# A change to a kernel

A Trainium2 kernel in Tile. Each change is traced through the code before it is run; then its result is given, and at the end why.

## The inputs

From the reference program:

~~~python
D_MODEL = 1024
BATCH = 1
SEQ = 512
DEPTH = 1
GRID_W = 64
CTX_LEN = 256
D_A = D_MODEL
HEAD_A = 64
H_A = D_A // HEAD_A
R_W = 64
R_A = 64
R_G = 128
SHIFT_W = 3
GN_EPS = 64e-5
D_B = D_MODEL
CHUNK = 128
G_B = 8
C_B = D_B // G_B
N_EXP = 16
CAP_FACTOR = 2
D_FF = 2 * D_MODEL
N_RWKV = 3 * D_A + 2 * R_W + 2 * R_A + R_G
N_IN = N_RWKV + 2 * D_B + 2 * D_MODEL
ALPHA = (2 * DEPTH) ** 0.25
BETA = (8 * DEPTH) ** -0.25
LN_EPS = 1e-5
kernel_name = "hybrid_rwkv7_gmlp_ecmoe_diffusion_block"
_first_inputs = setup_inputs
_narrow_inputs = setup_inputs
~~~

The reference program's inputs, by name, type and shape:

~~~text
x: float32 [1, 512, 1024]
c: float32 [1, 1024]
ctx: float32 [1, 256, 1024]
c_ctx: float32 [1024]
ada_w: float32 [1, 1024, 6144]
ada_b: float32 [1, 6144]
w_in: float32 [1, 1024, 7552]
shift_conv: float32 [1, 3, 3456]
w0: float32 [1, 2, 1024]
w2: float32 [1, 2, 64, 1024]
a0: float32 [1, 2, 1024]
a2: float32 [1, 2, 64, 1024]
g2: float32 [1, 128, 1024]
k_k: float32 [1, 1024]
k_a: float32 [1, 1024]
r_k: float32 [1, 16, 64]
lnx_g: float32 [1, 1024]
lnx_b: float32 [1, 1024]
sgu_ln_g: float32 [1, 1024]
sgu_ln_b: float32 [1, 1024]
sgu_w: float32 [1, 8, 128, 128]
sgu_b: float32 [1, 8, 128]
w_branch_a: float32 [1, 1024, 1024]
w_branch_b: float32 [1, 1024, 1024]
w_out: float32 [1, 1024, 1024]
ln1_g: float32 [1, 1024]
ln1_b: float32 [1, 1024]
router_w: float32 [1, 1024, 16]
exp_w1: float32 [1, 16, 1024, 2048]
exp_w3: float32 [1, 16, 1024, 2048]
exp_w2: float32 [1, 16, 2048, 1024]
ln2_g: float32 [1, 1024]
ln2_b: float32 [1, 1024]
~~~

## The kernel

This version passes the check below. Parts that the changes do not touch are left out, as marked.

~~~python
from contextlib import ExitStack
import concourse.bass as bass
import concourse.tile as tile
from concourse import mybir
from concourse._compat import with_exitstack
F32 = mybir.dt.float32
F32R = mybir.dt.float32r
I32 = mybir.dt.int32
AF = mybir.ActivationFunctionType
OP = mybir.AluOpType
AX = mybir.AxisListType
PSUM = bass.MemoryType.PSUM
DRAM = bass.MemoryType.DRAM
D = 1024
KT = 8
TL = 512
TC = 256
TT = TL + TC
C = 64
NCX = TC // C
NCL = TL // C
NC = NCX + NCL
NE = 16
ALPHA = 2.0 ** 0.25
# ... lines 25 to 36 stand in the diff
@with_exitstack
def block_kernel(es: ExitStack, tc, x, ctx, cT, ada_w, ada_b, pc, rows, w_ch, w_vs, w2, a2, g2, sgu_w,
                 wba, wbb, w_out, rw, e1, e3, e2, out):
    nc = tc.nc
    V, S, G, PE, SY = nc.vector, nc.scalar, nc.gpsimd, nc.tensor, nc.sync
    cp = es.enter_context(tc.tile_pool(name="const", bufs=1))
    sm = es.enter_context(tc.tile_pool(name="small", bufs=2))
    keep = es.enter_context(tc.tile_pool(name="keep", bufs=1))
    big_cm = tc.tile_pool(name="big", bufs=1)
    big = big_cm.__enter__()
    pp = es.enter_context(tc.tile_pool(name="ps", bufs=8, space=PSUM))
    dp = es.enter_context(tc.tile_pool(name="dr", bufs=1, space=DRAM))
# ... lines 49 to 53 left out
    def T(shape, name="t", dt=F32):
        return big.tile(shape, dt, name=nm(name), tag="big", bufs=NBIG)
    def K(shape, name="t", dt=F32):
        return keep.tile(shape, dt, name=nm(name), tag="keep", bufs=NKEEP)
    def P(name="p"):
        return pp.tile([128, 512], F32, name=nm(name), tag="ps")
    def mm(o, l, r, start=True, stop=True):
        PE.matmul(o, l, r, start=start, stop=stop, skip_group_check=True)
    def mm3(o, l, r, start, stop):
        mm(o, l[0], r[0], start, False)
        mm(o, l[0], r[1], False, False)
        mm(o, l[1], r[0], False, stop)
    cTt = cp.tile([128, KT, 2], F32, name="cTt")
    SY.dma_start(cTt, cT)
    pcol = cp.tile([128, NPC], F32, name="pcol")
    SY.dma_start(pcol, pc)
    def col(name, i):
        j = PC[name] + i
        return pcol[:, j:j + 1]
    jp = T([128, 128], "jp", I32)
    G.iota(jp, pattern=[[1, 128]], base=0, channel_multiplier=-1)
    ident = cp.tile([128, 128], F32, name="ident")
    V.tensor_scalar(ident, jp, 0.0, None, op0=OP.is_equal)
# ... lines 77 to 82 left out
    for h in (0, 64):
        G.iota(jd[h:h + 64], pattern=[[1, 64]], base=0, channel_multiplier=-1)
        G.iota(js[h:h + 64], pattern=[[1, 64]], base=0, channel_multiplier=1)
# ... lines 86 to 88 left out
    V.tensor_scalar(mS, jd, 0.0, None, op0=OP.is_gt)
    V.tensor_scalar(mF, jd, 0.0, None, op0=OP.is_ge)
    V.tensor_scalar(mR, js, 63.0, None, op0=OP.is_lt)
    rmask = T([128, TT], "rmask")
    G.memset(rmask, 1.0)
    G.memset(rmask[:, ::C], 0.0)
    iotas = cp.tile([128, 64], F32, name="iotas")
    G.iota(iotas, pattern=[[1, 64]], base=1, channel_multiplier=0, allow_small_or_imprecise_dtypes=True)
# ... lines 97 to 99 left out
    V.tensor_scalar(hka, hka, 0.5, None, op0=OP.mult)
    V.tensor_scalar(omka, pcol[:, PC["k_a"]:PC["k_a"] + 8], -1.0, 1.0, op0=OP.mult, op1=OP.add)
# ... lines 102 to 105 left out
    def rstd(v, n, eps, scale=1.0):
# ... lines 107 to 109 left out
        V.tensor_scalar(a, v, scale, eps, op0=OP.mult, op1=OP.add)
        V.tensor_scalar(t.bitcast(I32), a.bitcast(I32), 1, None, op0=OP.logical_shift_right)
# ... lines 112 to 176 left out
    for i in range(6):
        xt = T([128, D], "x")
        SY.dma_start(xt, ctx[i * 128:(i + 1) * 128, :] if i < 2 else x[(i - 2) * 128:(i - 1) * 128, :])
        xts.append(xt)
    def ada_load(n):
        ws = []
        for q in range(4):
            w = T([128, 2, 512], "adaw")
            SY.dma_start(w, ada_w[:, 2 * q:2 * q + 2, n * 512:(n + 1) * 512])
            ws.append(w)
        return ws
    def ada_chunk(ws):
        p = P("ada")
        for k in range(KT):
            g = k % 4
            mm(p[32 * g:32 * g + 32, :], sP[:, k, :], ws[k // 2][:, k % 2, :], start=(k < 4), stop=(k >= 4))
        a = T([128, 512], "adao")
        S.activation(a, p, AF.Copy)
# ... lines 195 to 199 left out
    for i in range(6):
        V.tensor_scalar(xts[i], xts[i], mv6[:, i, 0:1], r6[:, i:i + 1], op0=OP.subtract, op1=OP.mult)
    def ada_cols(n):
        a = ada_chunk(aw.pop(n))
# ... lines 204 to 208 left out
        V.tensor_reduce(dst, p.rearrange("p (b g m) -> p b m g", b=4, g=4)[:, :, 0:2, :], AX.X, OP.add)
        V.tensor_tensor(dst, dst, adab_col[:, which, b0:b0 + 4, None].to_broadcast([128, 4, 2]), OP.add)
        if which == 1:
            V.tensor_scalar(dst, dst, 1.0, None, op0=OP.add)
# ... lines 213 to 222 left out
    plain, zi, late = {}, {}, {"row": [], "wi": 0}
    na = 0
    for t, j in UNITS:
        zi[t, j] = len(wsrc)
        wsrc.append((wbb[j] if t == "b" else w_ch[{"u": 27, "s": 43, "a": 35}[t] + j]).rearrange("p k n -> p (k n)"))
        plain[len(wsrc)] = lambda w, k=na: ada_part(k, w)
        wsrc.append(ada_w[:, na % 8, 2048 + (na // 8) * 1024:3072 + (na // 8) * 1024])
        na += 1
    zw = WStream(wsrc, ahead=2, pre=2, plain=plain)
    zw.load_to(3)
    w2p, a2p = [], []
    for d in range(2):
        for lst, src, nme in ((w2p, w2, "w2p"), (a2p, a2, "a2p")):
            t = T([128, D], nme)
            for h in (0, 64):
                SY.dma_start(t[h:h + 64, :], src[d])
            lst.append(t)
    hL = [[K([128, 2, TL], "hL", F32R) for _ in range(4)] for _ in range(2)]
    hC = [[K([128, 4, TC], "hC", F32R) for _ in range(2)] for _ in range(2)]
    def hl(k):
        return hL[0][k // 2][:, k % 2, :], hL[1][k // 2][:, k % 2, :]
    def hc(k):
        return hC[0][k // 4][:, k % 4, :], hC[1][k // 4][:, k % 4, :]
    def pair_w(lst):
        for d in range(2):
            t = lst[d]
            lst[d] = w = K([128, D], "wp", F32R)
            S.activation(w, t, AF.Copy)
# ... lines 251 to 266 stand in the diff
            ada_cols(k // 4)
            ada_cols(k // 4 + 2)
            if k:
                zw.step()
        for (dst, i0, n, j) in ((hl(k), 2, 4, 0), (hc(k), 0, 2, 1)):
            p = P("ht")
            w = n * 128
            for i in range(n):
                PE.transpose(p[:, i * 128:i * 128 + 128], xts[i0 + i][:, k * 128:k * 128 + 128], ident)
            t = T([128, TL], "hf")
            V.tensor_scalar(t[:, :w], p[:, :w], md[:, 1, k, j:j + 1], md[:, 0, k, j:j + 1], op0=OP.mult, op1=OP.add)
            S.activation(dst[0], t[:, :w], AF.Copy)
            G.tensor_tensor(dst[1], t[:, :w], dst[0].bitcast(F32), OP.subtract)
    def zmm(w, want_ctx):
# ... lines 281 to 283 left out
        for k in range(KT):
            st, sp = k == 0, k == KT - 1
            hh, hlo = hl(k)
            mm(pl, wh[:, k, :], hh, st, False)
            mm(pl, wh[:, k, :], hlo, False, False)
            if want_ctx:
                ch_, cl = hc(k)
                mm(pc_[:, :TC], wh[:, k, :], ch_, st, False)
                mm(pc_[:, :TC], wh[:, k, :], cl, False, False)
                mm(pc_[:, :TC], wl[:, k, :], ch_, False, sp)
            mm(pl, wl[:, k, :], hh, False, sp)
        return pl, pc_
    def shifted(n, want_ctx, name):
        return shift_in(n, zmm(zw.get(n), want_ctx), name)
    def shift_in(n, ps, name):
# ... lines 299 to 301 left out
        o = T([128, TT if want_ctx else TL], name)
        w0c, w1c, w2c = (col("shift", i * 27 + t) for i in range(3))
        parts = [x for x in ((pc_, 0, TC), (pl, TC if want_ctx else 0, TL)) if x[0] is not None]
        for (pz, off, n) in parts:
            S.activation(o[:, off:off + n], pz[:, :n], AF.Identity, scale=w1c)
        for (pz, off, n) in parts:
            V.scalar_tensor_tensor(o[:, off + 1:off + n], pz[:, 0:n - 1], w0c, o[:, off + 1:off + n],
                                   op0=OP.mult, op1=OP.add)
            V.scalar_tensor_tensor(o[:, off:off + n - 1], pz[:, 1:n], w2c, o[:, off:off + n - 1],
                                   op0=OP.mult, op1=OP.add)
# ... lines 312 to 318 left out
    sdg = cp.tile([128, TL], F32, name="sdg")
# ... lines 320 to 324 left out
    Vd = [dp.tile([TT, D], F32, name=f"Vd{d}") for d in range(2)]
    Bd = dp.tile([KT, 128, TL], F32, name="Bd")
    spills = []
    def flush():
        for a, b in spills:
            SY.dma_start(a, b)
# ... lines 331 to 333 left out
    def both(l, r):
        p1, p2 = P("b1"), P("b2")
        mm(p1, l, r[:, TC:TT])
        mm(p2[:, :TC], l, r[:, 0:TC])
        return ((p2[:, :TC], slice(0, TC)), (p1, slice(TC, TT)))
    st_ = {}
    def z_k(ct, part):
        if part == 0:
            st_[ct] = {"ps": zmm(zw.get(3 + 3 * ct), True)}
        else:
            st_[ct]["k"] = shift_in(3 + 3 * ct, st_[ct].pop("ps"), "kt")
    def z_sq(ct):
        s = st_[ct]
        s["sq"] = T([128, TT], "sq")
        S.activation(s["sq"], s["k"], AF.Square, scale=col("k_k", ct))
    def z_v(ct, part=0):
        st_[ct]["v"] = shifted(5 + 3 * ct, True, "vt")
    def z_r(ct):
        st_[ct]["r"] = shifted(4 + 3 * ct, False, "rt")
    def prep_a(ct, d):
        s = st_[ct]
        cs = slice(ct * 128, ct * 128 + 128)
        p2 = P("b2")
# ... lines 357 to 366 stand in the diff
        for o, p, q, bias in s.pop(("ev", d)):
            t = s[o, d] = T([128, TT], o)
            S.activation(t[:, TC:], p, AF.Tanh, scale=0.5, bias=bias)
            S.activation(t[:, :TC], q, AF.Tanh, scale=0.5, bias=bias)
    def rev(ap, d):
        return ap[:, ::-1] if d else ap
    def prep_scan(ct, d):
        s = st_[ct]
        a, sg = s["a", d], s["g", d]
        V.tensor_scalar(sg, sg, 1.0, None, op0=OP.add)
        L = s["L", d] = T([128, TT], "L")
        V.tensor_tensor_scan(L, rmask, rev(sg, d), 0.0, OP.mult, OP.add)
        kd = s["kd", d] = T([128, TT], "kd")
        S.activation(kd, a, AF.Identity, scale=col("k_a", ct), bias=omka[:, ct:ct + 1])
        Ge = s["Ge", d] = T([128, NC, C + 1], "Ge")
        G.memset(Ge[:, :, 0:1], 1.0)
        S.activation(Ge[:, :, 1:], ch(L), AF.Exp, scale=-0.5 * DEC)
        S.activation(L, L, AF.Exp, scale=0.5 * DEC)
        S.activation(gC[:, d, :, ct], Ge[:, :, C], AF.Copy)
# ... lines 386 to 388 left out
    def prep_akk(ct, d):
        s = st_[ct]
        V.scalar_tensor_tensor(s["a", d], s["a", d], 1.0, s["sq"], op0=OP.add, op1=OP.mult)
    def prep_ro(ct, d):
# ... lines 393 to 399 left out
        spills.append((Rd_[d, ct], ro))
    def prep_rk(ct):
        s = st_[ct]
        s["rk"] = T([128, TL], "rk")
        V.scalar_tensor_tensor(s["rk"], s["r"], col("r_k", ct), s["kd", 0][:, TC:], op0=OP.mult, op1=OP.mult)
    def prep_sg(ct, d):
        s = st_[ct]
        kd, sg = s.pop(("kd", d)), s.pop(("g", d))
        V.tensor_mul(sg, s["L", d], rev(kd, d))
        for e in range(2):
            h = slice(e * 64, e * 64 + 64)
            spills.append((Xd_[d, ct, h, :, 1 - e, :], ch(sg)[h]))
    def prep_al(ct, d):
        s = st_[ct]
        kk, Ge = s["sq"], s.pop(("Ge", d))
        al = T([128, NC, C], "al")
        V.tensor_mul(al, Ge[:, :, 0:C], ch(kk) if d == 0 else ch(kk)[:, ::-1, ::-1])
        spills.append((Ad_[d, ct], al))
    def prep_L(ct, d):
        s = st_[ct]
        L, a = s.pop(("L", d)), s.pop(("a", d))
        V.scalar_tensor_tensor(L, L, 0.5, rev(a, d), op0=OP.mult, op1=OP.mult)
        for e in range(2):
            h = slice(e * 64, e * 64 + 64)
            spills.append((Xd_[d, ct, h, :, e, :], ch(L)[h]))
    def prep_k(ct):
# ... lines 426 to 429 left out
        S.activation(rs, rs, AF.Exp, scale=-0.5)
    def prep_kk(ct):
        s = st_[ct]
        V.scalar_tensor_tensor(s["sq"], s["k"], col("k_k", ct), s["sq"], op0=OP.mult, op1=OP.mult)
    def prep_v(ct):
        s = st_[ct]
        cs = slice(ct * 128, ct * 128 + 128)
        for d, src in enumerate((s["v"], s.pop("vr"))):
            vs = T([128, 6, 128], "vs")
            for lo, n in ((0, 4), (4, 2)):
                p = P("vT")
                for i in range(n):
                    t0 = (lo + i) * 128
                    PE.transpose(p[:, i * 128:i * 128 + 128], src[:, t0:t0 + 128], ident)
                S.activation(vs[:, lo:lo + n, :], p[:, :n * 128].rearrange("p (a b) -> p a b", a=n), AF.Copy)
            spills.append((Vd[d][:, cs].rearrange("(a p) n -> p a n", p=128), vs))
    def prep_bonus(ct):
        s = st_[ct]
        pb = P("bon")
        mm(pb, bones, s["rk"])
        bo = T([128, TL], "bo")
        V.tensor_mul(bo, pb, s["v"][:, TC:])
        spills.append((Bd[ct], bo))
    vg = []
    def z_vs(n, i):
        if n == 0:
            vg.append(T([128, D], "vg"))
# ... lines 457 to 461 left out
        S.activation(vg[i][:, n * 512:n * 512 + 512], p, AF.Gelu)
    def prep_vr(ct):
        s = st_[ct]
        s["vr"] = T([128, TT], "vr")
        S.activation(s["vr"].rearrange("p (a b) -> p a b", b=128),
                     s["v"].rearrange("p (a b) -> p a b", b=128)[:, :, ::-1], AF.Copy)
# ... lines 468 to 478 left out
    Mo = dp.tile([4, 128, D], F32, name="Mo")
    ones = cp.tile([128, 128], F32, name="ones")
    G.memset(ones, 1.0)
    def ada_begin(wi):
        a = late["a", wi] = T([128, D], "adacc")
        G.memset(a, 0.0)
        SY.dma_start(a[0:1, :], ada_b[2 * wi:2 * wi + 2, :].rearrange("a n -> (a n)")[None, :])
    def ada_part(k, w):
        wi, k = divmod(k, 8)
        a = late["a", wi]
        V.scalar_tensor_tensor(a, w, sC[:, k:k + 1], a, op0=OP.mult, op1=OP.add)
# ... lines 490 to 496 stand in the diff
            z_k(ct, 0)
            if ct:
                prep_d1(ct - 1)
            else:
                zw.step()
            zw.step()
            z_k(ct, 1)
            if ct:
# ... lines 505 to 512 left out
            zw.step()
# ... lines 514 to 524 left out
            zw.step()
            if ct > KT - 3:
                zw.step()
# ... lines 528 to 530 left out
        st_["ws"] = [zw.get(ZV + q) for q in range(4)]
        zw.eng = G
        z_vs(0, 0)
        zw.step()
# ... lines 535 to 538 left out
        zw.step()
        z_vs(0, 2)
        zw.step()
        z_vs(0, 3)
        ada_begin(0)
        zw.pre = 2
        st_["ws"] = [zw.get(ZV + 4 + q) for q in range(4)]
    for i in range(4):
        z_vs(1, i)
    st_.pop("ws")
# ... lines 549 to 563 left out
    def halves(e):
        return (slice(0, 64), slice(64, 128)) if e == 0 else (slice(64, 128), slice(0, 64))
# ... lines 566 to 583 left out
    def prep(si, d):
# ... lines 585 to 588 left out
        for b in range(2):
            p = P("sc").rearrange("p (c e n) -> p c e n", c=4, e=2)
            for q in range(4):
                ct = 4 * b + q
                mm(p[:, q], xx[:, ct].rearrange("p s n -> p (s n)"), al[:, :, ct, :])
            cc = slice(4 * b, 4 * b + 4)
            for e in range(2):
                own, oth = halves(e)
                S.activation(ap[own, cc, :], p[own, :, e, :], AF.Copy)
            for e in range(2):
                own, oth = halves(e)
                V.tensor_tensor(al[oth, e, cc, :], p[oth, :, e, :],
                                mS[oth, None, :].to_broadcast([64, 4, C]), OP.mult)
    def wave_out(si):
        w, s = divmod(si, 2)
        av = AP_[si].rearrange("p d c i -> p (d c) i")
        for e in range(2):
            for h in range(2):
                r0 = e * 64 + h * 32
                SY.dma_start(Asd[w, h, s, e].rearrange("d c j i -> j (d c) i"), av[r0:r0 + 32, :, h * 32:h * 32 + 32])
    gens, waves = [], []
    def pump(n):
        while n > 0 and gens:
            if next(gens[0][1], None) is None:
                gens.pop(0)
            n -= 1
    def rank1(Dt, X, j):
        m, n = j + 1, 31 - j
        tv = tmpi[:, :m * n].rearrange("p (m i) -> p m i", m=m)
        V.tensor_tensor(tv, Dt[:, j, None, j + 1:].to_broadcast([128, m, n]),
                        X[:, 0:m, j:j + 1].to_broadcast([128, m, n]), OP.mult)
        V.tensor_tensor(X[:, 0:m, j + 1:], X[:, 0:m, j + 1:], tv, OP.subtract)
    def wave(w):
        Dt = T([128, 32, 32], "Dt")
        SY.dma_start(Dt, Asd[w].rearrange("h s e d c j i -> (h s e d c) j i"))
        X = T([128, 32, 32], "Xt")
        G.memset(X, 0.0)
        G.memset(X.rearrange("p a b -> p (a b)")[:, ::33], 1.0)
# ... lines 627 to 630 left out
        gens.append((w, gen()))
        waves.append((w, Dt, X))
    def wave_done():
        w, Dt, X = waves.pop(0)
        V.tensor_copy(Dt[0:64], X[0:64].rearrange("p m i -> p i m"))
        SY.dma_start(Xpd[w].rearrange("s e d c m i -> (s e d c) m i"), Dt[0:64])
        SY.dma_start(Xsd[w].rearrange("h s e d c m i -> (h s e d c) m i"), X)
    st_tp = {}
    def wave_in(si):
        w, s = divmod(si, 2)
        tp, x1 = st_tp["tp", si % 4], st_tp["x1", si % 2]
        TP[si], X1[si] = tp, x1
        tv = tp.rearrange("p d c i -> p (d c) i")
        for e in range(2):
            SY.dma_start(x1[e * 64:e * 64 + 32, e].rearrange("p d c i -> p (d c) i"),
                         Xpd[w, s, e].rearrange("d c m i -> m (d c) i"))
        for e in range(2):
            for h in range(2):
                r0 = e * 64 + h * 32
                SY.dma_start(tv[r0:r0 + 32, :, h * 32:h * 32 + 32], Xsd[w, h, s, e].rearrange("d c m i -> m (d c) i"))
    def static_pair(b):
        for i in (2 * b, 2 * b + 1):
            st_tp["tp", i] = K([128, 2, KT, C], "tp")
            V.memset(st_tp["tp", i], 0.0)
            if b == 0:
                st_tp["x1", i] = K([128, 2, 2, KT, 32], "x1")
                G.memset(st_tp["x1", i], 0.0)
    def statics(_):
# ... lines 659 to 665 stand in the diff
            for d in range(2):
                ro = st_tp["ro", d, b] = K([128, 2, KT, C], "ro")
                for e in range(2):
                    G.memset(ro[halves(e)[1], e], 0.0)
    def row(i, mk=None):
        t = (mk or T)([128, D], "row")
        SY.dma_start(t, rows[i:i + 1, :].to_broadcast([128, D]))
        return t
# ... lines 674 to 680 stand in the diff
            p = P("adr")
            mm(p, ones, a[:, hs])
            S.activation(m[:, hs], p, AF.Identity, bias=1.0 if wi == 2 else 0.0)
        spills.append((Mo[wi], m))
    def level(si):
        ap, x1, o1 = AP_.pop(si), X1.pop(si), st_tp["o1"]
        for d in range(2):
            p = P("l1")
            pv = p[:, :256].rearrange("p (c n) -> p c n", n=32)
            for ct in range(KT):
                for e in range(2):
                    r0 = e * 64 + 32
                    mm(pv[r0:r0 + 32, ct], ap[:, d, ct, 32:64], x1[:, e, d, ct, :])
            for e in range(2):
                r0 = e * 64 + 32
                S.activation(o1[r0:r0 + 32, e, d], pv[r0:r0 + 32], AF.Copy, scale=-1.0)
    def level2(si):
        tp, o1 = TP[si], st_tp["o1"]
        for d in range(2):
            p = P("l2")
            pv = p[:, :256].rearrange("p (c n) -> p c n", n=32)
            for ct in range(KT):
                for e in range(2):
                    mm(pv[e * 64:e * 64 + 32, ct], o1[:, e, d, ct, :], tp[:, d, ct, 32:64])
            for e in range(2):
                r0 = e * 64
                S.activation(tp[r0:r0 + 32, d, :, 32:64], pv[r0:r0 + 32], AF.Copy)
    def vload(dst, si, d):
        lat, c = cidx(si, d)
        t0 = (TC if lat else 0) + (c ^ d) * C
        src = Vd[d][t0:t0 + C, :].rearrange("t (c e n) -> t c e n", c=KT, e=2)
        SY.dma_start(dst[64:128, 0], src[:, :, 0, :])
        SY.dma_start(dst[0:64, 1], src[:, :, 1, :])
# ... lines 714 to 722 left out
    def ro_load(si):
        for d in range(2):
            lat, c = cidx(si, d)
            if lat:
                ro = RO[si, d] = st_tp["ro", d, si % 2]
                for e in range(2):
                    own, oth = halves(e)
                    SY.dma_start(ro[own, e], Rd_[d, :, own, c, :].rearrange("c p n -> p c n"))
    def keys_t(si):
        for d in range(2):
            bk = BK[si, d] = T([128, KT, 2, C], "bk")
            xx = XX[si, d]
            for b in range(2):
# ... lines 736 to 738 left out
                S.activation(bk[:, 4 * b:4 * b + 4], p.rearrange("p (c e n) -> p c e n", c=4, e=2), AF.Copy)
    yt = [None] * 4
    QS = {}
    def zed(si, d):
        al, sv, zn = AL.pop((si, d)), SV[si, d], st_tp["zn", d]
        zp = P("zp").rearrange("p (c n) -> p c n", c=KT)
        for ct in range(KT):
            for e in range(2):
                mm(zp[halves(e)[0], ct], al[:, e, ct, :], sv[:, e, ct, :])
        S.activation(zn[0:64, 0], zp[0:64], AF.Copy, scale=-1.0)
        S.activation(zn[64:128, 1], zp[64:128], AF.Copy, scale=-1.0)
    def you(si, d):
        tp, uv, zn = TP[si][:, d], UV[si, d], st_tp["zn", d]
        up = P("up").rearrange("p (c n) -> p c n", c=KT)
        for ct in range(KT):
            for e in range(2):
                mm(up[halves(e)[0], ct], tp[:, ct, :], zn[:, e, ct, :])
        S.activation(uv[0:64, 0], up[0:64], AF.Copy)
        S.activation(uv[64:128, 1], up[64:128], AF.Copy)
    def state(si, d):
        bk, sv, uv, svn = BK.pop((si, d)), SV[si, d], UV[si, d], SV[si + 1, d]
        u = uidx(si, d)
        sp = P("sp").rearrange("p (c n) -> p c n", c=KT)
        for ct in range(KT):
            for e in range(2):
                mm(sp[halves(e)[0], ct], bk[:, ct, e, :], uv[:, e, ct, :])
        for e in range(2):
            own, _ = halves(e)
            V.tensor_tensor(svn[own, e], sp[own], sv[own, e], OP.add)
            V.tensor_tensor(svn[own, e], svn[own, e], gC[own, d, u, :, None].to_broadcast([64, KT, C]), OP.mult)
    def query(si, d):
        xx, ro = XX.pop((si, d)), RO[si, d]
        qs = QS[si, d] = T([128, 2, KT, C], "qs")
        mq = mR if d else mF
        for b in range(2):
            p = P("qs").rearrange("p (c e n) -> p e c n", c=4, e=2)
            for q in range(4):
                ct = 4 * b + q
                mm(p[:, :, q], xx[:, ct].rearrange("p s n -> p (s n)"), ro[:, :, ct, :])
            for e in range(2):
                V.tensor_tensor(qs[:, e, 4 * b:4 * b + 4, :], p[:, e], mq[:, None, :].to_broadcast([128, 4, C]), OP.mult)
    def why(si):
        got = []
        for d in range(2):
            lat, c = cidx(si, d)
            tt = c // 2
            if yt[tt] is None:
                yt[tt] = K([128, D], "y")
            got.append((RO.pop((si, d)), QS.pop((si, d)), SV.pop((si, d)), UV.pop((si, d)), yt[tt],
                        slice((c % 2) * 64, (c % 2) * 64 + 64), (c < NCL // 2) == (d == 0)))
        for b in range(2):
            ps = [P("yp") for _ in range(2)]
            for q in range(4):
                ct = 4 * b + q
                for e in range(2):
                    cs = slice(q * 128 + e * 64, q * 128 + e * 64 + 64)
                    for p, (ro, qs, sv, uv, _, hs, _) in zip(ps, got):
                        mm(p[hs, cs], ro[:, e, ct, :], sv[:, e, ct, :], start=True, stop=False)
                    for p, (ro, qs, sv, uv, _, hs, _) in zip(ps, got):
                        mm(p[hs, cs], qs[:, e, ct, :], uv[:, e, ct, :], start=False, stop=True)
            for p, (ro, qs, sv, uv, y, hs, first) in zip(ps, got):
                dst = y[hs, b * 512:b * 512 + 512]
                if first:
# ... lines 802 to 811 stand in the diff
        ug[g] = T([128, TL], "u")
        S.activation(ug[g], pl, AF.Gelu)
    def u_s(g):
        p = P("sgu")
# ... lines 816 to 823 stand in the diff
            ysH.append(K([128, 2, TL], "ysH", F32R))
            ysL.append(K([128, 2, TL], "ysL", F32R))
        H, L = ysH[g // 2][:, g % 2, :], ysL[g // 2][:, g % 2, :]
        S.activation(H, u, AF.Copy)
        V.tensor_tensor(L, u, H.bitcast(F32), OP.subtract)
    def gate_s(j):
        pl, _ = zmm(zw.get(zi["s", j]), False)
        gg_[j] = T([128, TL], "gs")
        S.activation(gg_[j], pl, AF.Sigmoid)
    def mul(gs, p, j):
        V.tensor_mul(gs, gs, p)
        spills.append((Md[j], gs))
    def gate_b(j):
        wh, wl = (t.rearrange("p (k n) -> p k n", k=KT) for t in zw.get(zi["b", j]))
# ... lines 838 to 840 left out
        late_mul.append((gg_.pop(j), p, j))
    def gate_a(j):
        pl, _ = zmm(zw.get(zi["a", j]), False)
        ga = T([128, TL], "ga")
        S.activation(ga, pl, AF.Sigmoid)
        spills.append((Gd[j], ga))
    def prep_one(s):
        for d in range(2):
            prep(s, d)
            if s in DROP:
                XX.pop((s, d))
# ... lines 852 to 891 left out
    run = {"u": u_z, "s": gate_s, "b": gate_b, "a": gate_a}
    zw.pre = 2
    zw.ahead = 3
    zw.eng = V
    with tc.manual_schedule():
        hook("u", -1)
        mv4 = cp.tile([128, 4, 2], F32, name="mv4")
        for i in range(4):
            ln_stats(vg[i], mv4[:, i, :])
# ... lines 901 to 914 stand in the diff
                while lag:
                    u_s(lag.pop(0))
            hook(t, j)
            while len(late_mul) > (t == "b"):
# ... lines 919 to 927 stand in the diff
        for e in range(2):
            V.memset(SV[0, d][halves(e)[0], e], 0.0)
    PLAN = (
        "K0 V0 a4.0 r a4.1 o4 t S1 z0.0 X0 R4 z0.1 y0.0 y0.1 s0.0 s0.1 p8 a5.0 a5.1 z1.1 o5 v2 U1 V1 K1 X1 p2 "
        "i2 i3 S2 z1.0 y1.0 y1.1 s1.0 s1.1 U2 V2 p8 K2 X2 S3 z2.0 z2.1 y2.0 y2.1 s2.0 s2.1 p8 U3 V3 K3 X3 S4 "
        "z3.0 z3.1 p8 l6 F2 y3.0 y3.1 D2 i4 s3.0 s3.1 a6.0 l7 a6.1 o6 i5 U4 V4 K4 X4 S5 z4.0 z4.1 q4.0 q4.1 "
        "a7.0 a7.1 o7 v3 R5 y4.0 s4.0 y4.1 s4.1 p8 w4 p4 U5 V5 K5 X5 p4 S6 z5.0 z5.1 p4 q5.0 q5.1 p8 l8 F3 R6 "
        "y5.0 y5.1 D3 i6 i7 s5.0 a8.0 a8.1 s5.1 o8 w5 l9 U6 V6 K6 X6 S7 z6.1 q6.0 q6.1 z6.0 a9.0 a9.1 o9 v4 "
        "R7 y6.0 y6.1 s6.0 s6.1 p8 w6 p4 U7 V7 K7 X7 p4 S8 z7.0 z7.1 p4 q7.0 q7.1 p8 l10 F4 R8 y7.0 y7.1 D4 "
        "i8 i9 s7.0 s7.1 a10.0 a10.1 o10 w7 l11 U8 V8 K8 X8 S9 z8.0 z8.1 q8.0 q8.1 a11.0 a11.1 o11 v5 R9 y8.0 "
        "y8.1 s8.0 s8.1 p8 w8 p4 U9 V9 K9 X9 p2 S10 z9.0 z9.1 q9.1 p4 q9.0 p8 F5 R10 y9.0 y9.1 D5 i10 i11 "
# ... lines 939 to 947 left out
    OPS = {
        "z": zed, "q": query, "y": you, "s": state, "w": why, "a": prep, "p": pump, "l": prep_load, "o": wave_out,
        "v": wave, "F": finish_wave, "D": lambda w: wave_done(), "i": wave_in, "R": ro_load, "U": uv_load, "S": sv_load,
        "V": level, "K": keys_t, "X": level2, "t": static_pair, "r": statics_ro,
# ... lines 952 to 963 left out
    def gnorm(half):
# ... lines 965 to 967 left out
        for o in range(2):
            V.tensor_reduce(mu[:, o], yv[o], AX.X, OP.add)
        V.tensor_scalar(mu, mu, 1.0 / 64, None, op0=OP.mult)
        yield 1
        for o in range(2):
            V.tensor_tensor(yv[o], yv[o], mu[:, o, :, None].to_broadcast([128, 16, 64]), OP.subtract)
            sq = T([128, 16, 64], "gsq")
            G.tensor_tensor(sq, yv[o], yv[o], OP.mult)
            yield 1
            V.tensor_reduce(vr[:, o], sq, AX.X, OP.add)
        rg = rstd(vr.rearrange("p a b -> p (a b)"), 32, GN_EPS, 1.0 / 64).rearrange("p (a b) -> p a b", a=2)
        for o in range(2):
            G.tensor_tensor(yv[o], yv[o], rg[:, o, :, None].to_broadcast([128, 16, 64]), OP.mult)
    def readout_load(half):
        bo = []
        for i in HALF[half]:
            t = T([128, KT, 128], "bo")
            SY.dma_start(t, Bd[:, :, i * 128:i * 128 + 128].rearrange("c p n -> p c n"))
            G.tensor_tensor(t, t, pcol[:, PC["lnx_b"]:PC["lnx_b"] + 8][:, :, None].to_broadcast([128, KT, 128]), OP.add)
            bo.append(t)
        gb = []
        for src in (Gd, Md):
            for b in range(2):
                t = T([128, 4, 256], "gb")
                for o, i in enumerate(HALF[half]):
                    SY.dma_start(t[:, :, o * 128:o * 128 + 128],
                                 src[4 * b:4 * b + 4, :, i * 128:i * 128 + 128].rearrange("c p n -> p c n"))
                gb.append(t)
        GB[half] = bo, gb
    def readout(half):
        H = [K([128, 4, 256], "yAH", F32R) for _ in range(2)]
# ... lines 999 to 1022 left out
    def branch_a(half, side=None):
# ... lines 1024 to 1029 left out
        for n, j in enumerate(range(KT) if half == 0 else JORD):
# ... lines 1031 to 1047 left out
            S.activation(hd, t, AF.Copy)
            if tail:
                V.tensor_tensor(*tail)
            tail = (mL[j // 4][:, j % 4, :], t, hd.bitcast(F32), OP.subtract)
# ... lines 1052 to 1060 left out
    R = st_tp
    def out_mm(half, outs, mg, last=False):
        ps = {(o, n): P("yx") for o in outs for n in range(2)}
        def term(q, k, w, ns):
            for o in outs:
                l = tuple(m[k // 4][:, k % 4, o * 128:o * 128 + 128] for m in mg)
                for n in ns:
                    cs = slice(n * 512, n * 512 + 512)
                    mm3(ps[o, n], l, (w[0][:, cs], w[1][:, cs]), q == 0, q == KT - 1)
# ... lines 1070 to 1085 left out
    HS = (slice(0, 512), slice(512, 1024))
    def out_ln(half, outs, ps):
        tiles = [HALF[half][o] for o in outs]
        n = len(tiles)
        mv = sm.tile([128, n, 2], F32, name=nm("mv"), tag=f"mv{n}")
        for q, (o, i) in enumerate(zip(outs, tiles)):
            t = acc[i] = K([128, D], "x1")
            st = sm.tile([128, 2, 6], F32, name=nm("st"), tag="st")
            for h, hs in enumerate(HS):
                V.tensor_mul(t[:, hs], ps[o, h], R["gt1"][:, hs])
                V.scalar_tensor_tensor(t[:, hs], R["x", i][:, hs], ALPHA, t[:, hs], op0=OP.mult, op1=OP.add)
                V.bn_stats(st[:, h, :], t[:, hs])
# ... lines 1098 to 1100 left out
        for q, i in enumerate(tiles):
            for hs in HS:
                t = acc[i][:, hs]
                V.scalar_tensor_tensor(t, t, mv[:, q, 0:1], R["l1g"][:, hs], op0=OP.subtract, op1=OP.mult)
                V.scalar_tensor_tensor(t, t, r[:, q:q + 1], R["l1b"][:, hs], op0=OP.mult, op1=OP.add)
        yield
        mv = cp.tile([128, n, 2], F32, name=nm("mw"))
        for q, i in enumerate(tiles):
            ln_stats(acc[i], mv[:, q])
        r = rstd(mv[:, :, 1], n, LN_EPS)
        rk = cp.tile([128, n], F32, name=nm("rk"))
        V.tensor_copy(rk, r)
        for q, i in enumerate(tiles):
            ST2[i] = mv[:, q], rk[:, q:q + 1]
        yield
        for q, i in enumerate(tiles):
# ... lines 1117 to 1124 stand in the diff
        w = R["rw2"] = K([128, 2, KT, NE], "rw2")
        for i in range(2):
            V.tensor_tensor(w[:, i], R["rw"], cols[:, i, :, None].to_broadcast([128, KT, NE]), OP.mult)
    def router_prep():
        w = R["rw2"]
        p = P("rc")
        for k in range(KT):
            mm(p[:, :2 * NE].rearrange("p (i e) -> p i e", i=2), ones, w[:, :, k, :], k == 0, k == KT - 1)
        R["rc"] = cp.tile([128, 2 * NE], F32, name="rc")
        S.activation(R["rc"], p[:, :2 * NE], AF.Copy)
    def router_a(i):
        h = acc[i]
        hT = HT[i] = T([128, KT, 128], "h2T")
        for b in range(2):
# ... lines 1139 to 1141 left out
            S.activation(hT[:, 4 * b:4 * b + 4, :], p.rearrange("p (a b) -> p a b", a=4), AF.Copy)
    def router_l(i):
        p, hT = P("lg"), HT.pop(i)
        LG[i] = p
        for k in range(KT):
            mm(p[:, :NE], hT[:, k, :], R["rw2"][:, 1, k, :], start=(k == 0), stop=(k == KT - 1))
    def router_b(i):
        p = LG.pop(i)
        mv, r = ST2.pop(i)
        a = aff[:, i, :]
        V.scalar_tensor_tensor(a, R["rc"][:, NE:], mv[:, 0:1], p[:, :NE], op0=OP.mult, op1=OP.subtract)
        V.scalar_tensor_tensor(a, a, r, R["rc"][:, :NE], op0=OP.mult, op1=OP.subtract)
# ... lines 1154 to 1156 left out
        S.activation(a, a, AF.Exp, scale=-1.0, bias=mx, accum_out=sme)
        V.reciprocal(sme, sme)
        V.tensor_scalar(a, a, sme, None, op0=OP.mult)
# ... lines 1160 to 1162 left out
    def srow(src, mk=None):
        t = (mk or T)([128, D], "srow")
        SY.dma_start(t, src)
        return t
# ... lines 1167 to 1172 left out
    aws = WStream(wa_src + wo_src + [wa_src[j] for j in JORD[len(JRES):]] + [wo_src[k] for k in KORD[len(KRES):]],
                  ahead=2, pre=4, eng=lambda n: (V, G)[n % 2] if n < 14 else G)
    gn = [gnorm(0), gnorm(1)]
    def early(si, at):
        if si == nst - 2:
            if at == 0:
                st_tp["g2"] = T([128, D], "g2")
                SY.dma_start(st_tp["g2"], g2)
# ... lines 1181 to 1190 left out
                readout(0)
    with tc.manual_schedule():
        run_plan(PLAN)
    run_plan(PLAN_END, early)
    S.activation(zcol2[:, 1:2], zcol, AF.Exp)
    readout_load(1)
    R["s2c"] = cp.tile([128, 2, KT], F32, name="s2c")
    for i in range(2):
        SY.dma_start(R["s2c"][:, i, :], Mo[1 + i, 0, :].rearrange("(k p) -> p k", p=128))
# ... lines 1200 to 1207 stand in the diff
    def side_a():
        for n, _ in enumerate(gn[1]):
            if n == 1:
                router_cols()
            yield
    sa = side_a()
    branch_a(0, sa)
    drain(sa)
    router_prep()
    readout(1)
    for i in HALF[0]:
        R["x", i] = srow(x[i * 128:(i + 1) * 128, :])
    ps = out_mm(0, (0, 1), MG.pop(0))
# ... lines 1221 to 1223 left out
    for i in HALF[1]:
        R["x", i] = srow(x[i * 128:(i + 1) * 128, :])
    mg = MG.pop(1)
    next(side), next(side)
    ps = out_mm(1, (0,), mg)
    sid1 = out_ln(1, (0,), ps)
    next(sid1), next(sid1)
    ps = out_mm(1, (1,), mg, True)
# ... lines 1232 to 1251 left out
    for i in range(4):
        S.activation(acc[i], acc[i], AF.Copy, scale=ALPHA)
    S.activation(zcol2[:, 1:2], zcol, AF.Silu)
    wks = K([NE, 2, TL], "wk")
    wk, slot = wks[:, 0], wks[:, 1]
    m8 = cp.tile([NE, 8], F32, name="m8")
    for r in range(8):
        src = wk if r else affT
        V.max(m8, src)
        V.match_replace(wk, m8, src, -1.0)
    V.tensor_scalar(wk, wk, 0.0, None, op0=OP.is_lt)
    V.tensor_tensor_scan(slot, on16, wk, 0.0, OP.mult, OP.add)
# ... lines 1264 to 1269 left out
    gt2 = srow(Mo[3], K)
    big_cm.__exit__(None, None, None)
    wpool = es.enter_context(tc.tile_pool(name="wide", bufs=1, reuse_waits="tile"))
    ohs, xes, ohT, gv, yes, hidTs = {}, {}, {}, {}, {}, {}
    def wload(shape, *srcs):
        t = wpool.tile(shape, F32, name=nm("we"), tag="wide", bufs=NBIG // 2)
        for d, src in srcs:
            SY.dma_start(d(t) if d else t, src)
        return t
    def one_hot(e0):
        o = ohs[e0] = K([128, 4, 128], "oh")
        for i in range(4):
            V.tensor_tensor(o[:, i].rearrange("p (e s) -> p e s", e=2), iotas[:, None, :].to_broadcast([128, 2, 64]),
                            sl[:, i, e0:e0 + 2, None].to_broadcast([128, 2, 64]), OP.is_equal)
        xes[e0] = K([128, KT, 128], "xe")
    def gather(e0, k0, k1):
        p = P("xe")
        for k in range(k0, k1):
# ... lines 1288 to 1294 stand in the diff
        p = P("ohT")
        for i in range(4):
            PE.transpose(p[:, i * 128:i * 128 + 128], oh[:, i], ident)
        S.activation(t, p, AF.Copy)
        g = gv[e0] = sm.tile([128, 1], F32, name=nm("gate"), tag="gate")
        p = P("gate")
        for i in range(4):
            mm(p[:, :2], oh[:, i], aff[:, i, e0:e0 + 2], start=(i == 0), stop=(i == 3))
        for j in range(2):
            V.tensor_copy(g[j * 64:j * 64 + 64], p[j * 64:j * 64 + 64, j:j + 1])
    AHEAD = {0: [(2, 4)], 1: [(4, 6)], 2: [(6, 8)]}
    def hidden(e):
        j = e % 2
        X = xes[e - j][:, :, j * 64:j * 64 + 64]
        pn = [P("hh") for _ in range(4)]
        for k in range(KT):
            ks = slice(k * 128, k * 128 + 128)
            wa = wload([128, 2048], (None, e1[e, ks, :]))
            wb = wload([128, 2048], (None, e3[e, ks, :]))
            for n in range(4):
                ns = slice(n * 512, n * 512 + 512)
                mm(pn[n][0:64], X[:, k, :], wa[:, ns], start=(k == 0), stop=(k == KT - 1))
                mm(pn[n][64:128], X[:, k, :], wb[:, ns], start=(k == 0), stop=(k == KT - 1))
# ... lines 1318 to 1320 left out
        if j:
            xes.pop(e - 1)
        hds = [K([64, 2, 512], "hd") for _ in range(2)]
# ... lines 1324 to 1328 left out
    def hidden_t(e, hds):
        hT = hidTs[e] = K([128, 16, 64], "hidT")
        for b, hd in enumerate(hds):
# ... lines 1332 to 1336 left out
            S.activation(hT[:, b * 8:b * 8 + 8, :], p.rearrange("p (a b) -> p a b", a=8), AF.Copy)
    def merge(e, p, cs, same=False):
        j = e % 2
        rs = slice(j * 64, j * 64 + 64)
        y = yes[e - j][rs, cs]
        if not same:
            S.activation(y, p, AF.Copy)
        V.scalar_tensor_tensor(y, p if same else y, gv[e - j][rs], gt2[rs, cs], op0=OP.mult, op1=OP.mult)
    def spread(e0, cs, st=None):
        for i in range(4):
            p = P("co")[:, :cs.stop - cs.start]
            mm(p, ohT[e0][:, i * 128:i * 128 + 128], yes[e0][:, cs])
            V.tensor_add(acc[i][:, cs], acc[i][:, cs], p)
            if st is not None:
                V.bn_stats(fst[:, i, st, :], acc[i][:, cs])
    def back(e):
        if e % 2 == 0:
            yes[e] = K([128, D], "ye")
        hidT = hidTs.pop(e)
        py = P("ye")
        for c in range(8):
            wc = wload([128, 2, 1024], (None, e2[e, c * 256:c * 256 + 256, :].rearrange("(p j) n -> p j n", j=2)))
            for j in range(2):
                f = 2 * c + j
                for n in range(2):
                    mm(py[n * 64:n * 64 + 64], hidT[:, f, :], wc[:, j, HS[n]], start=(f == 0), stop=(f == 15))
# ... lines 1363 to 1367 left out
    for e in range(NE):
# ... lines 1369 to 1371 left out
        if e:
            back(e - 1)
        if e % 2 == 0:
            route_back(e)
        elif e + 1 < NE:
            gather(e + 1, 0, 4)
            gather(e + 1, 4, KT)
        hidden_t(e, hds)
        if e % 2 == 0 and e:
# ... lines 1381 to 1387 stand in the diff
    hn = cn // 2
    for c in range(4):
        cs = slice(c0, c0 + cn)
        py = P("ye")
        for b in range(2):
            wc = wload([128, 4, 2, cn], *[
                ((lambda t, q=q: t[:, q]), e2[e, (4 * b + q) * 256:(4 * b + q) * 256 + 256, cs].rearrange("(p j) n -> p j n", j=2))
                for q in range(4)])
            for q in range(8):
                for n in range(2):
                    mm(py[n * 64:n * 64 + 64, :hn], hidT[:, 8 * b + q, :], wc[:, q // 2, q % 2, n * hn:n * hn + hn],
                       start=(b == 0 and q == 0), stop=(b == 1 and q == 7))
        for n in range(2):
            merge(e, py[n * 64:n * 64 + 64, :hn], slice(c0 + n * hn, c0 + n * hn + hn), n == 1)
        if c:
            spread(e - 1, prev, c - 1)
        prev = cs
        c0 += cn
    spread(e - 1, prev, 3)
    with tc.manual_schedule():
# ... lines 1408 to 1412 left out
        for i in (1, 3):
            S.activation(acc[i], acc[i], AF.Identity, bias=nmu[:, i:i + 1])
            G.tensor_tensor(acc[i], acc[i], l2[0], OP.mult)
        V.scalar_tensor_tensor(acc[0], acc[0], mv[:, 0, 0:1], l2[0], op0=OP.subtract, op1=OP.mult)
        r = rstd(mv[:, :, 1], 4, LN_EPS)
        for i in (0, 2, 1, 3):
            if i == 2:
                V.scalar_tensor_tensor(acc[i], acc[i], mv[:, i, 0:1], l2[0], op0=OP.subtract, op1=OP.mult)
            V.scalar_tensor_tensor(acc[i], acc[i], r[:, i:i + 1], l2[1], op0=OP.mult, op1=OP.add)
            SY.dma_start(out[i * 128:i * 128 + 128, :], acc[i])
def _layout(i):
    import numpy as np
    g = {k: np.asarray(v) for k, v in i.items()}
    def pcols(a):
        return np.ascontiguousarray(a).reshape(-1, 128).T
    def blocks(w):
        k, n = w.shape
        return np.ascontiguousarray(w.reshape(k // 128, 128, n // 128, 128).transpose(2, 1, 0, 3))
    w_in = g["w_in"][0]
    nr = 3456
    w_ch = np.concatenate([w_in[:, :nr + 1024], w_in[:, nr + 2048:]], axis=1)
    w_vs = w_in[:, nr + 1024:nr + 2048]
    ada_w = g["ada_w"][0]
    ada_b = g["ada_b"][0]
    sw = g["shift_conv"][0]
# ... lines 1438 to 1444 stand in the diff
        "cT": np.stack([g["c"][0].reshape(128, 8), g["c_ctx"].reshape(128, 8)], axis=-1),
# ... lines 1446 to 1453 stand in the diff
        "a2": g["a2"][0],
        "g2": g["g2"][0],
        "sgu_w": g["sgu_w"][0].transpose(2, 0, 1),
        "wba": blocks(g["w_branch_a"][0]),
        "wbb": blocks(g["w_branch_b"][0]),
        "w_out": g["w_out"][0],
        "rw": g["router_w"][0].reshape(8, 128, 16).transpose(1, 0, 2),
        "e1": g["exp_w1"][0],
# ... lines 1462 to 1464 left out
def kernel(**inputs):
    import numpy as np
# ... lines 1467 to 1470 left out
    for name, a in _layout(inputs).items():
        a = np.ascontiguousarray(a)
        arrays[f"in_{name}"] = a
        args.append(nc.dram_tensor(f"in_{name}", a.shape, mybir.dt.from_np(a.dtype), kind="ExternalInput").ap())
# ... lines 1475 to 1478 left out
    return r.results[0]["out_0_dram"].reshape(1, 512, 1024)
~~~

## The check

Each version is built for the chip and then run in the instruction-level simulator with its race detector on. The run must end, and the outputs must be finite and agree with the reference within bounds. A version can fail by a data race, a semaphore race, a deadlock, NaN or inf, wrong values, a read of memory that it has not written, or a refusal by the build. The simulator fills memory that was never written with NaN and refuses most reads of bytes that still belong to an earlier tile. Tile gives a tile its slot at its first write; tiles of one tag take their slots in the order in which the code first writes them, while other ready work may be reordered; a deadlock over slots is found when the kernel is built. The race detector takes semaphore waits and drains, with what follows from them, as order. Queue order serves between TensorE's matmuls and transposes, except in the row-tile case below; on another engine it does not order a compute instruction's write after an earlier compute instruction's read, whatever the distance. It also counts as data races, when nothing orders them, two engines on one PSUM bank and 32-partition quadrant, reads included; two matmuls from different row tiles of one tiling mode into one bank and quadrant; and two Pool instructions in which different Q7 cores both read or both write the same 16 partitions, the cores being counted from each operand's start partition. A wait on an engine's compute instruction covers its earlier compute instructions. Most reads of SBUF or PSUM bytes last written under another tensor's name are refused, padding included.

## Change 1, to the kernel above

~~~diff
--- before.py
+++ after.py
@@ -25,12 +25,12 @@
 LN_EPS = 1e-5
 GN_EPS = 64e-5
 DEC = float(__import__("math").exp(-0.5))
-NKEEP = 17
-NBIG = 32
+NKEEP = 16
+NBIG = 33
 PC = {}
 _n = 0
 for _k, _w in (("w0", 16), ("a0", 16), ("k_k", 8), ("k_a", 8), ("lnx_g", 8), ("lnx_b", 8), ("r_k", 8),
-               ("shift", 81), ("ada_b", 16), ("ln1_g", 8), ("ln1_b", 8)):
+               ("shift", 81), ("ada_b", 16), ("ln1_g", 8), ("ln1_b", 8), ("sg_g", 8), ("sg_b", 8)):
     PC[_k] = _n
     _n += _w
 NPC = _n
@@ -251,16 +251,17 @@
             h = slice(64 - 64 * d, 128 - 64 * d)
             V.tensor_tensor(w[h], t[h], w[h].bitcast(F32), OP.subtract)
     def pair_x(t):
+        A, B = (T([128, 2, TL], n, F32R) for n in ("xp", "xl"))
+        Cc = T([128, 4, TC], "xc", F32R)
         hs = []
         for d in range(2):
             h, o = slice(64 * d, 64 * d + 64), slice(64 - 64 * d, 128 - 64 * d)
-            x2 = T([128, TT], "xp", F32R)
-            S.activation(x2[h], t[h], AF.Copy)
-            SY.dma_start(x2[o].bitcast(F32), x2[h].bitcast(F32))
-            lo = T([128, TT], "xl", F32R)
-            G.memset(lo[o].bitcast(F32), 0.0)
-            V.tensor_tensor(lo[h], t[h], x2[h].bitcast(F32), OP.subtract)
-            hs.append((x2, lo))
+            for x2, lo, ts in ((A[:, d], B[:, d], slice(TC, TT)), (Cc[:, d], Cc[:, 2 + d], slice(0, TC))):
+                S.activation(x2[h], t[h, ts], AF.Copy)
+                SY.dma_start(x2[o].bitcast(F32), x2[h].bitcast(F32))
+                G.memset(lo[o].bitcast(F32), 0.0)
+                V.tensor_tensor(lo[h], t[h, ts], x2[h].bitcast(F32), OP.subtract)
+            hs.append(((A[:, d], B[:, d]), (Cc[:, d], Cc[:, 2 + d])))
         return hs
     for k in range(KT):
         if k % 4 == 0:
@@ -357,10 +358,10 @@
         ev = s["ev", d] = []
         for o, lst, src, bias, off in (("g", w2p, dwt, "w0", TC), ("a", a2p, dat, "a0", 0)):
             p = P("b1")
-            w, (xh, xl) = lst[d][:, cs], src[d]
-            for o_, t_ in ((p, slice(TC, TT)), (p2[:, off:off + TC], slice(0, TC))):
-                mm(o_, w, xh[:, t_], True, False)
-                mm(o_, w, xl[:, t_], False, True)
+            w = lst[d][:, cs]
+            for o_, (xh, xl) in zip((p, p2[:, off:off + TC]), src[d]):
+                mm(o_, w, xh, True, False)
+                mm(o_, w, xl, False, True)
             ev.append((o, p, p2[:, off:off + TC], col(bias, d * 8 + ct)))
     def prep_tanh(ct, d):
         s = st_[ct]
@@ -490,7 +491,7 @@
         if k == 4 and wi < 3:
             ada_begin(wi + 1)
         if k == 7:
-            late["row"].append(a)
+            late["row"].append((zw.ns, a))
     zw.pre = -1
     with tc.manual_schedule():
         for ct in range(KT):
@@ -659,7 +660,7 @@
         for d in range(2):
             st_tp["zn", d] = K([128, 2, KT, C], "zn")
             G.memset(st_tp["zn", d], 0.0)
-        st_tp["o1"] = K([128, 2, 2, KT, 32], "o1")
+        st_tp["o1"] = T([128, 2, 2, KT, 32], "o1")
         S.activation(st_tp["o1"].rearrange("p a b c i -> p (a b c i)"), zcol.to_broadcast([128, D]), AF.Copy)
     def statics_ro():
         for b in range(2):
@@ -674,7 +675,7 @@
     Md = dp.tile([KT, 128, TL], F32, name="Md")
     Gd = dp.tile([KT, 128, TL], F32, name="Gd")
     def ada_row(wi):
-        a = late["row"].pop(0)
+        a = late["row"].pop(0)[1]
         m = T([128, D], "mod")
         for h in range(2):
             hs = slice(h * 512, h * 512 + 512)
@@ -802,10 +803,19 @@
                     S.activation(dst, p[hs], AF.Copy)
                 else:
                     V.tensor_tensor(dst, dst, p[hs], OP.add)
-    sg_g, sg_b, sb_r = row(0), row(1), row(2)
+    sb_r = row(0)
     swt = T([128, 8, 128], "swt")
     SY.dma_start(swt, sgu_w)
+    sbt = T([128, 8, 128], "sbt")
     ug, gg_, late_mul = {}, {}, []
+    def sgu_bias():
+        for h in range(2):
+            p = P("cs")
+            mm(p, ones, swt[:, 4 * h:4 * h + 4, :])
+            for q in range(4):
+                g = 4 * h + q
+                V.scalar_tensor_tensor(sbt[:, g, :], p[:, q * 128:q * 128 + 128], col("sg_b", g),
+                                       sb_r[:, g * 128:g * 128 + 128], op0=OP.mult, op1=OP.add)
     ysH, ysL = [], []
     def u_z(g):
         pl, _ = zmm(zw.get(zi["u", g]), False)
@@ -816,8 +826,8 @@
         for i in range(4):
             mm(p[:, i * 128:i * 128 + 128], vg[i][:, g * 128:g * 128 + 128], swt[:, g, :])
         t = T([128, 4, 128], "sgt")
-        V.tensor_tensor(t, p.rearrange("p (a b) -> p a b", a=4),
-                        sb_r[:, None, g * 128:g * 128 + 128].to_broadcast([128, 4, 128]), OP.add)
+        V.scalar_tensor_tensor(t, p.rearrange("p (a b) -> p a b", a=4), col("sg_g", g),
+                               sbt[:, g, None, :].to_broadcast([128, 4, 128]), op0=OP.mult, op1=OP.add)
         u = ug.pop(g)
         V.tensor_mul(u, t.rearrange("p a b -> p (a b)"), u)
         if g % 2 == 0:
@@ -901,14 +911,14 @@
         r4 = rstd(mv4[:, :, 1], 4, LN_EPS)
         for i in range(4):
             V.tensor_scalar(vg[i], vg[i], mv4[:, i, 0:1], r4[:, i:i + 1], op0=OP.subtract, op1=OP.mult)
-            V.tensor_mul(vg[i], vg[i], sg_g)
-            V.tensor_add(vg[i], vg[i], sg_b)
         lag = []
         for t, j in UNITS:
             zw.eng = V
             run[t](j)
             if t == "u":
                 lag.append(j)
+                if j == 0:
+                    sgu_bias()
             if lag and (len(lag) > 2 or t != "u"):
                 u_s(lag.pop(0))
             if t == "s" and j == 0:
@@ -919,9 +929,11 @@
                 mul(*late_mul.pop(0))
             if t in "sa":
                 flush()
-            if late["row"]:
+            if late["row"] and late["row"][0][0] < zw.ns - 3:
                 ada_row(late["wi"])
                 late["wi"] += 1
+        if late["row"]:
+            ada_row(late["wi"])
         hook("end", 0)
     flush()
     for d in range(2):
@@ -1117,8 +1129,6 @@
             t, h = acc[i], K([128, D], "h2")
             h2t[i] = h
             ln_apply(h, t, mv[:, q], rk[:, q:q + 1])
-            G.tensor_tensor(h, h, R["sc2"], OP.mult)
-            G.tensor_tensor(h, h, R["sh2"], OP.add)
             yield
     def router_cols():
         cols = R["s2c"]
@@ -1200,8 +1210,7 @@
     R["rw"] = K([128, KT, NE], "rw")
     SY.dma_start(R["rw"], rw)
     R["gt1"] = srow(Mo[0], K)
-    R["l1g"], R["l1b"] = row(3, K), row(4, K)
-    R["sh2"], R["sc2"] = srow(Mo[1], K), srow(Mo[2], K)
+    R["l1g"], R["l1b"] = row(1, K), row(2, K)
     affon = K([NE, 2, TL], "affT")
     affT, on16 = affon[:, 0], affon[:, 1]
     G.memset(on16, 1.0)
@@ -1288,7 +1297,9 @@
             for i in range(4):
                 mm(p[:, (k - k0) * 128:(k - k0) * 128 + 128], h2t[i][:, k * 128:k * 128 + 128], ohs[e0][:, i],
                    start=(i == 0), stop=(i == 3))
-        S.activation(xes[e0][:, k0:k1, :], p[:, :(k1 - k0) * 128].rearrange("p (a b) -> p a b", b=128), AF.Copy)
+        for k in range(k0, k1):
+            S.activation(xes[e0][:, k, :], p[:, (k - k0) * 128:(k - k0) * 128 + 128], AF.Identity,
+                         scale=R["s2c"][:, 1, k:k + 1], bias=R["s2c"][:, 0, k:k + 1])
     def route_back(e0):
         oh = ohs.pop(e0)
         t = ohT[e0] = K([128, TL], "ohT")
@@ -1381,7 +1392,7 @@
             for n in range(2):
                 spread(e - 2, HS[n])
             ohT.pop(e - 2), yes.pop(e - 2), gv.pop(e - 2)
-    l2 = row(5, K), row(6, K)
+    l2 = row(3, K), row(4, K)
     fst = K([128, 4, 4, 6], "fst")
     e, hidT = NE - 1, hidTs.pop(NE - 1)
     c0, cn, prev = 0, 256, None
@@ -1438,7 +1449,7 @@
     pc = np.concatenate([
         pcols(g["w0"][0]), pcols(g["a0"][0]), pcols(g["k_k"][0]), pcols(g["k_a"][0]), pcols(g["lnx_g"][0]),
         pcols(g["lnx_b"][0]), pcols(g["r_k"][0]), pcols(sw), pcols(ada_b[:2048]),
-        pcols(g["ln1_g"][0]), pcols(g["ln1_b"][0])], axis=1)
+        pcols(g["ln1_g"][0]), pcols(g["ln1_b"][0]), pcols(g["sgu_ln_g"][0]), pcols(g["sgu_ln_b"][0])], axis=1)
     return {
         "x": g["x"][0],
         "ctx": g["ctx"][0],
@@ -1446,8 +1457,7 @@
         "ada_w": ada_w.reshape(128, 8, 6144),
         "ada_b": ada_b[2048:].reshape(8, 512),
         "pc": pc,
-        "rows": np.stack([g["sgu_ln_g"][0], g["sgu_ln_b"][0], g["sgu_b"][0].reshape(-1), g["ln1_g"][0],
-                          g["ln1_b"][0], g["ln2_g"][0], g["ln2_b"][0]]),
+        "rows": np.stack([g["sgu_b"][0].reshape(-1), g["ln1_g"][0], g["ln1_b"][0], g["ln2_g"][0], g["ln2_b"][0]]),
         "w_ch": blocks(w_ch),
         "w_vs": w_vs.reshape(8, 128, 2, 512).transpose(2, 1, 0, 3),
         "w2": g["w2"][0],
~~~

### Trace

1. The hunks, in order.
 - Constants: keep has 16 slots instead of 17, big has 33 instead of 32, and PC gains sg_g and sg_b.
 - `pair_x`: three 4 KiB big tiles replace four 3 KiB ones.
 - `prep_a`'s matmuls (inside the `b1`/`b2` hunk): they zip over the new operand pairs.
 - `late["row"]`: it now holds `(zw.ns, a)`.
 - `o1`: moves from keep to big.
 - `ada_row`: takes `[1]` of the tuple.
 - SGU: rows sg_g and sg_b go; `sbt` and `sgu_bias` come; `u_s` uses a fused op; the two V ops on `vg` go.
 - Unit loop: the mod row is delayed, with one call after the loop.
 - `out_ln`: the two Pool ops on `h` go.
 - Rows: renumbered, and sh2 and sc2 are dropped.
 - `gather`: evacuates per k with scale and bias.
 - Layout: `pc` is widened and `rows` is reduced to five.

2. Space. Keep tiles such as `K([128, D], ...)` take 4096 B, and so do the largest big tiles such as `[128, 2, 512]`. Keep loses 4096 B and big gains 4096 B. `pcol` grows by 16 floats, from 185 to 201 columns, or 64 B. The wide pool has `NBIG // 2` = 16 buffers both before and after. The full total cannot be formed from the printed lines, and growth is 64 B.

3. Keep slots: does 16 suffice? At the start hL is 2×4 = 8, hC is 4 and `wp` is 4, so 16. In the scan, zn is 2, tp 4, x1 2, ro 4 and y 4, again 16; `o1` would have been the seventeenth and now sits in big. In the unit phase hL 8 and ysH/ysL 8 make 16. When the hooks run the statics is left out.

4. Keep slots in the experts. Standing tiles are acc 4, h2 4 and gt2 1, so 9. At an even middle e, before `back(e-1)`, the others are hd 2, hidT[e-1], ohT[e-2], yes[e-2], oh[e] and xe[e], which is 7: total 16. `back` frees hidT[e-1], `route_back` adds ohT[e] (16) and then drops oh[e], and `hidden_t` adds hidT[e] (16). At odd e: hd 2, yes[e-1], ohT[e-1], oh[e+1], xe[e+1], hidT[e], which is 7 with 9, again 16. At the end, h2 is gone before the two l2 rows and `fst` matter. In `out_ln(1, ...)` sh2 and sc2 are absent, so that phase gains two slots against one lost. No printed point demands a seventeenth.

5. Big slots. `pair_x` called for dwt and dat holds 6 instead of 8. In the unit phase sg_g and sg_b vanish, `sb_r` ends after `sgu_bias`, and `sbt` takes its place. The `adacc` tile is held a few steps longer, and NBIG has grown by one. `o1` costs one once the statics run. The complete live list stands in left-out lines, so no overflow can be shown.

6. `pair_x` coverage: is any byte read unwritten? For d=0, h is 0:64 and o is 64:128. `A[:, 0][h]` comes from ACT, `A[:, 0][o]` from the DMA, `B[:, 0][o]` from memset, `B[:, 0][h]` from V. For d=1 the halves swap in column 1. Cc columns 0 and 1 hold the high parts, 2 and 3 the low parts, each filled likewise at 256 wide. All four writers cover 128 partitions under the right name. The DMA writes the half opposite to the one it reads, so its source and destination are disjoint. Tile places the cross-engine waits.

7. Operand match in `prep_a`. `zip((p, p2[:, off:off + TC]), src[d])` pairs p (512 columns) with `(A[:, d], B[:, d])`, taken from `slice(TC, TT)`, and p2's 256 columns with Cc from `slice(0, TC)`. That is the former latent/context split. On `p2` the groups at off 256 and 0 open and close one after the other in disjoint columns, so neither start flag damages the other's finished data: the Trainium skill's PSUM page says the flag clears bits, not data.

8. SGU algebra. Formerly the sum over s of (n·g + b)·w[s,t], plus sb[t]. Now g·(sum of n·w) + b·(sum of w) + sb[t]. `mm(p, ones, swt[:, 4 * h:4 * h + 4, :])` gives the column sums on all partitions, 4×128 = 512 columns, one bank. For h=1, q=3, g is 7: p columns 384:512, `sb_r` 896:1024. `pcols` maps channel g·128+p to column g, row p, matching output partitions from `vg[i][:, g * 128:...]`. The PC order and the concatenation order agree. Each fused V op has one PSUM tensor, so the one-PSUM-input limit of the Trainium skill's PSUM page holds. The output is 2-D and the moving operand 3-D, with equal counts of contiguous elements; nothing printed forbids it.

9. Is `sbt` written before `u_s` reads it? The u unit calls `sgu_bias` right after `lag.append(j)` when j is 0 and before any `u_s(lag.pop(0))` of that trip. UNITS itself is left out; u 0 being the first u closes it. `ones` is memset much earlier.

10. Mod rows: may two remain after the loop? 32 parts give four rows, at parts 7, 15, 23 and 31. Row 2 is stamped 8 units, about 16 stream entries, before row 3, so its test `< zw.ns - 3` passes in between. Row 3, stamped near the end, is taken by the call after the loop with `late["wi"]` = 3. Its spill is sent by `flush()` after `hook("end", 0)`, before `Mo[3]` is read into gt2. Where `zw.ns` is counted is left out.

11. `gather` algebra. `s2c[:, i]` loads `Mo[1 + i]` as `(k p) -> p k`, so index 0 is the shift and index 1 the scale with 1 already added by `bias=1.0 if wi == 2`. `router_cols` only reads it, and `router_b`'s use of `rw2[:, 1]` as the scale agrees. Output partitions of p are channels k·128+p, so `[128, 1]` scale and bias fit. Each expert takes 8 rounds of 8 = 64 tokens for 64 slots, so every one-hot column holds a single 1 and the bias enters once. The range (k0, k1) never exceeds four, so p's 512 columns suffice.

12. Removed Pool ops: `h` is now read straight from `ln_apply`, and Tile tracks that writer. The router works from `acc`, not `h`, so its logits are unaffected.

13. Row indices: stack order is sgu_b, ln1_g, ln1_b, ln2_g, ln2_b; uses are 0, (1, 2), (3, 4). They agree. `o1` in big is filled whole: 2·2·8·32 = 1024 from `zcol`, and its last reader precedes `big_cm.__exit__`.

14. Forecast. The riskiest access is the keep tag at exactly 16 live tiles, closed by the counts of steps 3 and 4 and by `T([128, 2, 2, KT, 32], "o1")`. What remains is slot pressure in unseen hook lines, which would be a deadlock. The algebra and coverage hold, so a pass is the likeliest outcome.

Verdict before the run: it passes the check (chance of passing: 82 in 100).

### Result

The version passed the check. It also gave the right result on a Trainium2 chip.

## Why change 1 passed

A near version deadlocked:

~~~text
DeadlockException: Deadlock detected!
Tile y1084_7397 (needed by I-7433, InstActivation from kernel.py::803) is waiting for a slot of tag 'keep' of pool 'keep' (bufs=16); all of that tag's slots are held by o1858_5000, ro870_5094, ro871_5097, ro872_5100, ro873_5103, tp831_4848, tp833_4852, tp876_5128, tp877_5130, x1832_4850, x1834_4854, y1001_6526, y1002_6527, y1083_7396, zn856_4996, zn857_4998.
Tile bk1098_7542 (needed by I-7543, InstMatmult from kernel.py::739) is waiting for a slot of tag 'ps' of pool 'ps' (bufs=8); all of that tag's slots are held by bk1094_7523, bk1095_7529, bk1097_7536, l11091_7484, l11092_7503, yp1086_7399, yp1087_7434, yp1088_7435.
[cut]
~~~

From that version to this one:

~~~diff
--- before.py
+++ after.py
@@ -661,5 +661,5 @@
             st_tp["zn", d] = K([128, 2, KT, C], "zn")
             G.memset(st_tp["zn", d], 0.0)
-        st_tp["o1"] = K([128, 2, 2, KT, 32], "o1")
+        st_tp["o1"] = T([128, 2, 2, KT, 32], "o1")
         S.activation(st_tp["o1"].rearrange("p a b c i -> p (a b c i)"), zcol.to_broadcast([128, D]), AF.Copy)
     def statics_ro():
~~~

The place that decides is tag 'keep', cut to `NKEEP = 16`, during the scan. Its tiles alive there once the last `y` is written are: `zn` 2, `tp` 4, `x1` 2, `ro` 4, and four `y` tiles from `yt[tt] = K([128, D], "y")`. That is 16, all the slots. `st_tp["o1"]` is written again by each `level` and read by each `level2`, so it too stays alive through the scan. What keeps the count at 16 is `st_tp["o1"] = T([128, 2, 2, KT, 32], "o1")`, which puts it on tag 'big'.

The near version differs in that line only. Its message lists the 16 holders: o1858, four `ro`, four `tp`, two `x1`, three `y`, two `zn`. The fourth `y`, y1084, waits for a slot at the activation that writes `dst`. The holders are still needed by later scan work, so none is released. The second wait, bk1098 for 'ps', likely follows: `yp` tiles, the kind that `why` fills, hold PSUM slots while their evacuation waits.

The rule comes from the message and the stated slot rule: a tile needs a free slot of its tag at its first write. The new operands, the SGU and gather algebra and the row numbers agree in the printed code and passed the run.

The trace in hindsight. Step 3 decided it: `zn is 2, tp 4, x1 2, ro 4 and y 4, again 16` and `` `o1` would have been the seventeenth ``. The message confirms this holder for holder, with three `y` and o1 in the slots and the fourth `y` waiting. One detail of step 11 is false: it puts the use of `rw2[:, 1]` in `router_b`, but the printed use, `R["rw2"][:, 1, k, :]`, is in `router_l`; `router_b` reads `R["rc"]`. The conclusion that index 1 is the scale stands. Steps 3, 5, 9 and 10 rested partly on left-out lines: the hooks that run the statics, the big live list, UNITS and the counting of `zw.ns`. The pass settles the slot doubts of steps 5 and 14 for the build, and the correct output settles the order doubts of steps 9 and 10.

To carry over. When a change lowers a tag's buffer count, count every tile of that tag alive in the tightest phase, including scratch kept alive by repeated rewriting, and check that the count does not exceed the slots left; where the tag was full, as `keep` was here, one tile has to go for each slot removed.
